# A change to a kernel

A Trainium2 kernel in raw Bass. Each change is traced through the code before it is run; then its result is given, and at the end why.

## The inputs

From the reference program:

~~~python
D_MODEL = 1024
BATCH = 1
SEQ = 512
DEPTH = 1
HEAD_DIM = 64
NSA_HEADS = 8
NSA_KV_GROUPS = 2
NSA_REP = NSA_HEADS // NSA_KV_GROUPS
SB_HEADS = 8
CMP_BLOCK = 32
CMP_STRIDE = 16
CMP_HIDDEN = 2 * HEAD_DIM
SEL_BLOCK = 64
SEL_TOPK = 8
WINDOW = 512
Q_BLOCK = 128
SEL_Q_CHUNK = 64
D_FF = -(-8 * D_MODEL // (3 * 256)) * 256
RMS_EPS = 1e-6
NEG_INF = -1e30
FORCE_PRIORITY = 1e4
ATTN_SCALE = 1.0 / math.sqrt(HEAD_DIM)
NSA_Q_DIM = NSA_HEADS * HEAD_DIM
NSA_KV_DIM = 6 * NSA_KV_GROUPS * HEAD_DIM
NSA_GATE_DIM = 3 * NSA_HEADS
SB_QKV_DIM = 3 * SB_HEADS * HEAD_DIM
MERGE_DIM = 2 * D_MODEL
D_IN = NSA_Q_DIM + NSA_KV_DIM + NSA_GATE_DIM + SB_QKV_DIM + MERGE_DIM
IN_SPLITS = (NSA_Q_DIM, NSA_Q_DIM + NSA_KV_DIM, NSA_Q_DIM + NSA_KV_DIM + NSA_GATE_DIM,
             NSA_Q_DIM + NSA_KV_DIM + NSA_GATE_DIM + SB_QKV_DIM)
PLE_DIM = 256
EPS = 1e-6
GM_WIDTH = 512
GM_GROUPS = 8
GM_CHUNK = 128
HG_HEADS = 4
HG_KEY = 128
HG_VAL = 128
HG_CHUNK = 64
HG_KW = HG_HEADS * HG_KEY
def setup_inputs(seed=0):
    out = dict(first_inputs(seed))
    for name, value in second_inputs(seed + 1).items():
        if name != "x":
            out[name + "_2"] = value
    return out
def setup_inputs(seed=0):
    import zlib
    import numpy as np
    out = dict(_drawn_inputs(seed))
    spreads = {}
    factors = {'cmp_pos_k': 53.061,
     'cmp_pos_v': 7.907,
     'gm_ln_g_2': 23.106,
     'gm_ln_b_2': 41.564,
     'hg_lb_param_2': 21.746,
     'g_ple_2': 6.163}
    for name, (base, spread) in spreads.items():
        noise = np.random.default_rng([zlib.crc32(name.encode()), seed]).standard_normal(out[name].shape)
        drawn = base * np.exp(spread * noise) if base else spread * noise
        out[name] = __import__('jax').numpy.asarray(drawn.astype(out[name].dtype))
    for name, factor in factors.items():
        out[name] = (out[name] * factor).astype(out[name].dtype)
    return out
~~~

## The kernel

This version passes the check below. Parts that the changes do not touch are left out, as marked.

~~~python
from contextlib import ExitStack, contextmanager
import numpy as np
import concourse.bass as bass
from concourse import mybir
ALU = mybir.AluOpType
ACT = mybir.ActivationFunctionType
AX = mybir.AxisListType
F32 = mybir.dt.float32
F32R = mybir.dt.float32r
I32 = mybir.dt.int32
U32 = mybir.dt.uint32
P = 128
D = 1024
KD = D // P
T = 512
NT = T // P
CH = 512
# ... lines 18 to 32 left out
CAP = 64
SPILL = 16
PAIRS = EXPERTS // 2
SLOTS = (PAIRS + SPILL) * P
NOBODY = 4 * T
RING = 4
LOW, HIGH = RING, RING + 1
U = CH
# ... lines 41 to 51 left out
        self.after = []
# ... lines 53 to 67 left out
def feature_tiles(w, c0, c1):
    return w[:, c0:c1].rearrange("(k p) n -> p k n", p=P)
class Build:
# ... lines 71 to 73 left out
        self.block = None
# ... lines 75 to 94 left out
    def sb(self, name, shape, dt=F32):
        return self.ctx.enter_context(self.nc.sbuf_tensor(name, shape, dt))
    def open_work(self):
        self.work = ExitStack()
        self.ctx.callback(self.close_work)
        self.w1flat, self.u_big, self.scr = (
            self.work.enter_context(self.nc.sbuf_tensor(f"{n}_{self.reopened}", [P, k * U], F32, side="right"))
            for n, k in (("w1flat", 8), ("u_big", 13), ("scr", 4)))
        self.reopened += 1
    def open_tail(self):
# ... lines 105 to 107 left out
        def take(name, units, dt=F32):
            return self.work.enter_context(self.nc.sbuf_tensor(f"{name}_tail", [P, units * U], dt, side="right"))
        self.w1flat = take("w1flat", 8)
# ... lines 111 to 124 left out
    def parts(self, name, shape):
        return self.area.enter_context(self.nc.sbuf_tensor(name, shape, F32R, side="right"))
# ... lines 127 to 130 left out
        self.block = None
    def sem(self, name):
        s = self.nc.alloc_semaphore(name=name)
        self.passing.append(s)
        return s
# ... lines 136 to 167 left out
    a, add = b.a, b.ch.add
# ... lines 169 to 207 left out
        b.c_merge2.append((gates, add(feature_tiles(a[up][0], 0, D), region=next(regions))))
# ... lines 209 to 222 left out
    b.ident = b.sb("ident", [P, P])
# ... lines 224 to 228 left out
    b.g1row = b.sb("g1row", [P, D])
    b.g2row = b.sb("g2row", [P, D])
    b.x_back = b.sem("x_back")
def stage_modulation(b):
# ... lines 233 to 238 left out
    loads, x_in, pool_done, cols, cols_out, silu, added, squared, var, root, inv, y_done, turned, raw, summed, mod, mul, ev_a, ev_d = (
# ... lines 240 to 244 left out
    with ExitStack() as ps_ctx:
        psv, psc = (ps_ctx.enter_context(nc.psum_tensor(f"op_{n}", [P, CH], F32)) for n in ("v", "c"))
        ps = [ps_ctx.enter_context(nc.psum_tensor(f"op_ps{i}", [P, CH], F32)) for i in range(4)]
        block = ps_ctx.enter_context(nc.Block())
# ... lines 249 to 342 left out
def stage_norm(b, name, mul, add, made=None, rows_out=None,
               residual_row=None, save=None):
    if made is not None or name in ("n2", "n3", "n4", "n5"):
# ... lines 346 to 348 left out
    sq_a, sq_d, var, root, inv, y_a, y_d, turned, ev_a, ev_d, passd = (
# ... lines 350 to 354 left out
        b.rows_saved, b.wr_in = b.sem("rows_saved"), b.sem("wr_in")
# ... lines 356 to 360 left out
    with ExitStack() as ps_ctx:
        ps = [ps_ctx.enter_context(nc.psum_tensor(f"{name}_ps{i}", [P, CH], F32)) for i in range(KD)]
        block = ps_ctx.enter_context(nc.Block())
# ... lines 364 to 438 left out
        mm = nc.tensor.matmul(ps, w[:, k, n0:n0 + P], hT[:, k, :], start=(k == 0), stop=(k == kt - 1))
    return mm
def product_rows(nc, ps, hT, t, w, kt, start=True, stop=True):
    for k in range(kt):
        mm = nc.tensor.matmul(ps, hT[:, k, t * P:t * P + P], w[:, k, :],
                              start=start and k == 0, stop=stop and k == kt - 1)
# ... lines 445 to 448 left out
    nc.tensor.matmul(ps, x[0], y[0], start=start, stop=False)
    nc.tensor.matmul(ps, x[0], y[1], start=False, stop=False)
    return nc.tensor.matmul(ps, x[1], y[0], start=False, stop=stop)
# ... lines 452 to 461 left out
        self.h_hi, self.h_lo, self.hi, self.lo, self.used = (
            b.sem(f"{name}_{n}") for n in ("h_hi", "h_lo", "w_hi", "w_lo", "w_used"))
# ... lines 464 to 493 left out
    def pe_T(self, pe, u, bank, done=None):
# ... lines 495 to 516 left out
        self.s_hi, self.w_hi, self.lo, self.used, self.scaled = (
            b.sem(f"{name}_{n}") for n in ("s_hi", "w_hi", "lo", "used", "scaled"))
# ... lines 519 to 564 left out
def stage_project1(b):
# ... lines 566 to 581 left out
    tiles += [(4, n * P, "T", b.skT[:, n, :]) for n in range(4)]
    tiles += [(5, t, "wide", b.sv[:, t, :]) for t in range(4)]
    NB = 6
    def directs(i):
        return sum(t[2] in ("rows", "gate") for t in tiles[:i + 1])
    b.acc2 = b.ring[:, 3]
    direct, ev_a, ev_d, cleared, bias_in, added = (b.sem(f"p1_{n}") for n in ("direct", "eva", "evd", "cleared", "bias", "added"))
    units, unit_of = [], []
    for i, (c, n0, kind, _) in enumerate(tiles):
# ... lines 591 to 594 left out
        elif kind in ("q", "T", "dup"):
            units.append((b.c_in[c], b.chunk(b.c_in[c])[:, :, n0:n0 + P], False))
    gates = [u for c in b.c_merge1[0][0] for u in units_T(b, c)]
    b.early = ExitStack()
# ... lines 599 to 601 left out
    with ExitStack() as ps_ctx:
        ps = [ps_ctx.enter_context(nc.psum_tensor(f"p1_ps{i}", [P, CH], F32)) for i in range(NB)]
        block = ps_ctx.enter_context(nc.Block())
# ... lines 605 to 624 left out
        def _(pe):
            for i, (c, n0, kind, _) in enumerate(tiles):
                if i >= NB and not (kind == "wide" and n0):
                    pe.wait_ge((ev_d, ev_a)[i % 2], (i - NB) // 2 + 1)
                bank = ps[i % NB]
# ... lines 630 to 655 left out
        def move(eng, copy, scaled, i, done):
            _, _, kind, dst = tiles[i]
            bank = ps[i % NB]
# ... lines 659 to 709 left out
def stage_compress(b):
# ... lines 711 to 725 left out
    st = b.small
    pool, sel, win, hsum, hact, kcp, kco, dchain, sc, scm, expd, shared, pt, pte, o, gsig, vz, kept = (
# ... lines 728 to 730 left out
    with ExitStack() as ps_ctx:
        def bank(n):
            return ps_ctx.enter_context(nc.psum_tensor(f"cmp_{n}", [P, CH], F32))
        ps_k, ps_h, ps_t, ps_s = bank("k"), bank("h"), [bank("t0"), bank("t1")], [bank("s0"), bank("s1")]
        ps_pos, ps_o, F = ps_t[0], [ps_k, ps_h, *ps_s], [bank("f0"), bank("f1")]
        block = ps_ctx.enter_context(nc.Block())
# ... lines 737 to 814 left out
        def _(dve):
# ... lines 816 to 831 left out
            for i in range(2):
                s = b.kvc[i].rearrange("p g (n m o) -> p o g m n", o=2, m=CMP_STRIDE // 2)
                pos = posT[:, i].rearrange("p (m o) -> p o m", o=2)
                for odd in range(2):
                    rows = slice(64 * odd, 64 * odd + 64)
# ... lines 837 to 849 left out
            for odd in range(2):
                rows = slice(64 * odd, 64 * odd + 64)
# ... lines 852 to 923 left out
def stage_attention(b):
# ... lines 925 to 945 left out
    zero = b.small[:, 41:42]
# ... lines 947 to 970 left out
    with ExitStack() as ps_ctx:
        def banks(n, k):
            return ps_ctx.enter_context(nc.psum_tensor(f"at_{n}", [P, k, CH], F32))
        ps_s = [banks(f"s{i}", 2) for i in range(2)]
        ps_t = banks("t", 2)
        ps_o = [banks(f"o{i}", 1) for i in range(2)]
        block = ps_ctx.enter_context(nc.Block())
# ... lines 978 to 1171 left out
def stage_merge(b, name, chunks, yaT, ybT, mT, x_load=None, h_wait=None):
# ... lines 1173 to 1180 left out
    st = b.steps = out1_steps(b, mT)
    with b.parts_area(), ExitStack() as ps_ctx:
        parts = Parts(b, name, units)
        ps_p, ps_g = ([ps_ctx.enter_context(nc.psum_tensor(f"{name}_{k}{i}", [P, CH], F32)) for i in range(2)] for k in "pg")
        block = b.block
# ... lines 1186 to 1271 left out
def stage_rows_out(b, name, srcT, chunks, gate_row=None):
    nc, a = b.nc, b.a
    kind = {"out1": "mod", "down": "twice", "out2": "rows"}[name]
# ... lines 1275 to 1278 left out
        b.arena_at = nc.sbuf_top
        b.reg_a_parts = nc.alloc_sbuf_tensor_at("h_high", [P, 8 * U], F32R, offset=b.reg_a_at)
        b.steps.slots += [arena_slot(b, 8, 18), arena_slot(b, 10, 22), arena_slot(b, 12, 14)]
    st = b.steps
    K = len(st.steps)
# ... lines 1284 to 1301 left out
        mul, add = b.mulcol[:, KD:2 * KD], b.modcol[:, 2 * KD:3 * KD]
    else:
        at = VAT["g_mix_2" if kind == "twice" else "g_ffn_2"]
        mul = b.vcol[:, at:at + KD]
    ready, added, eps_in, row_in, gained, sq, sqz, root, inv, made, turned, hi, lo, made32, unit_hi, ev_d, late = (
        b.sem(f"{name}_{n}") for n in ("ready", "added", "eps", "row", "gained", "sq", "sqz", "root", "inv", "made", "turned",
                                       "h_hi", "h_lo", "made32", "unit", "evd", "late"))
    if kind == "rows":
# ... lines 1310 to 1315 stand in the diff
        def turn_bank(t, k):
            return ps[k // 4 * NT + t][:, k % 4 * P:k % 4 * P + P]
# ... lines 1318 to 1336 left out
        def _(sp):
            if kind == "twice":
                sp.dma_start(row, a["norm_final_g"].partition_broadcast(P)).then_inc(row_in, 16)
            if kind == "rows":
                sp.wait_ge(b.wr_clear, 1)
                sp.dma_start(b.wr[:, :, 0:EGROUPS], feature_tiles(a["w_grp_2"][0], 0, EGROUPS)).then_inc(b.wr_in, 16)
                sp.dma_start(b.wr[:, :, EGROUPS:EGROUPS + EXPERTS], feature_tiles(a["w_exp_2"][0], 0, EXPERTS)).then_inc(b.wr_in, 16)
            b.load_until(sp, chunks[-1][-1] + 1 + RING)
            if kind == "rows":
# ... lines 1346 to 1348 left out
                for m in range(4):
                    load_expert(b, sp, m)
                for m, (_, _, c) in zip((4, 5), chunks):
# ... lines 1352 to 1357 stand in the diff
        @block.gpsimd
        def _(pool):
            if kind == "rows":
                pool.wait_ge(b.mx_stated, T // HG_CHUNK - 1)
            nc.gpsimd.memset(eps2, EPS * EPS).then_inc(eps_in, 1)
            nc.gpsimd.memset(eps, EPS).then_inc(eps_in, 1)
            if kind == "rows":
                nc.gpsimd.memset(b.wr, 0.0).then_inc(b.wr_clear, 1)
        @block.tensor
        def _(pe):
            for k in range(begin):
                pe.wait_ge(st.lo, 2 * (k + 1))
# ... lines 1370 to 1374 left out
                mm.then_inc(st.used, 1)
            def turn(t):
                pe.wait_ge(added, 2 * t + 2)
                pe.wait_ge(made, t + 1)
                for k in range(KD):
                    mm = nc.tensor.transpose(turn_bank(t, k), y[t][:, k * P:k * P + P], b.ident[:])
                    if k % 4 == 3:
                        mm.then_inc(turned, 1)
            for t in range(NT):
                for h in range(2):
                    for k in range(begin, K):
                        if t == 0 and h == 0:
                            pe.wait_ge(st.lo, 2 * (k + 1))
                        mm = st.products(ps[h * NT + t][:], k, t, h)
                    mm.then_inc(ready, 1)
# ... lines 1390 to 1395 stand in the diff
            for k in range(ahead, K):
                st.dve_gate(dve, k)
                st.dve_s(dve, k)
                st.dve_w(dve, k)
            if kind != "rows":
# ... lines 1401 to 1469 left out
        def _(act):
# ... lines 1471 to 1496 left out
            def split(t):
                for half in range(1 if kind == "rows" else 0, 2):
                    n = 2 * t + half
                    ks = range(4 * half, 4 * half + 4)
                    if kind == "mod":
                        act.wait_ge(made32, n + 1)
                        nc.scalar.copy(h_hi[:, 4 * half:4 * half + 4, t * P:t * P + P], h32[half]).then_inc(hi, 1)
# ... lines 1504 to 1510 left out
                    last.then_inc(hi, 1)
# ... lines 1512 to 1522 left out
            normed(3)
            for t in range(0 if kind == "twice" else 2, NT):
# ... lines 1525 to 1530 stand in the diff
def stage_ffn_up(b):
    nc = b.nc
    guT = b.s_ab[:, 0:KF * T].rearrange("p (k t) -> p k t", k=KF)
    silu, ev = (b.sem(f"up_{n}") for n in ("silu", "ev"))
    units = [(b.c_ffn[i // 2], b.chunk(b.c_ffn[i // 2], j)[:, :, i % 2 * P:i % 2 * P + P], i % 2 == 1 and j == 1)
             for i in range(KF) for j in range(2)]
    st = b.steps = down_steps(b, guT)
    with ExitStack() as ps_ctx:
        parts = Parts(b, "up", units, made=arena_parts(b))
        ps = [[ps_ctx.enter_context(nc.psum_tensor(f"up_ps{i}{j}", [P, CH], F32)) for j in range(2)] for i in range(4)]
        block = b.block
# ... lines 1542 to 1553 left out
        def _(act):
            for u in range(len(units)):
                parts.act_w(act, u + 1)
                if u % 2:
                    act.wait_ge(parts.used, u + 1)
# ... lines 1559 to 1577 left out
def stage_project2(b):
# ... lines 1579 to 1581 left out
    b.gu, b.gv, b.hqT, b.hfT, b.hi, b.hog = (four(4 * i, 4) for i in range(6))
# ... lines 1583 to 1595 left out
    with ExitStack() as ps_ctx:
        ps = [ps_ctx.enter_context(nc.psum_tensor(f"p2_ps{i}", [P, CH], F32)) for i in range(8)]
        block = b.block
# ... lines 1599 to 1606 left out
        def _(pe):
            for u in range(len(units)):
                bank = ps[u // 4 % 2 * 4:u // 4 % 2 * 4 + 4]
# ... lines 1610 to 1639 left out
def mixed_merge(b):
# ... lines 1641 to 1660 left out
    st, gs = b.small, b.small[:, 48:64]
# ... lines 1662 to 1678 left out
        block = b.block
# ... lines 1680 to 2021 left out
def early_product(nc, b, pe, ps, i):
    return product_rows(nc, ps[:], b.pT, i // 2, b.ple_w[:, :, i % 2 * CH:(i % 2 + 1) * CH], 2)
def keep_product(nc, b, ps, i):
    return nc.scalar.copy(b.pw_stage[i], ps[:])
def save_product(b, sp, i):
    sp.wait_ge(b.ple_out, i + 1)
    sp.dma_start(b.pw_dram[:, i * CH:(i + 1) * CH], b.pw_stage[i]).then_inc(b.pw_saved, 16)
def stage_router(b):
# ... lines 2030 to 2040 left out
    short, keep, listed = Area(b.u_big), Area(b.g1row), Area(b.g2row)
    b.slot = b.sb("slot", [P, 2 * NT], U32)
    b.weight = b.sb("weight", [P, 2 * NT])
    b.tok = b.sb("tok", [P, SLOTS // P], U32)
    b.tokf = b.sb("tokf", [P, SLOTS // P])
    b.tok_first = b.sb("tok_first", [P, 1], U32)
    b.key = b.sb("tok_key", [P, 2 * NT])
    b.share = b.sb("share", [P, SLOTS // P])
# ... lines 2049 to 2057 stand in the diff
    NE = EGROUPS + EXPERTS
    lgT, lg, tg, ohg = short.take(T), short.take(NT, NE), short.take(NT, EGROUPS), short.take(NT, EGROUPS)
    eg, sel, both, tt = short.take(NT, EGROUPS), short.take(NT, EXPERTS), short.take(NT + 1, EXPERTS), short.take(2 * NT, EXPERTS)
    (mg, pg, m1, m2, e2, r2, s1), at_rank = (short.take(NT) for _ in range(7)), short.take(2 * NT)
    before, join, zeros, io64 = short.take(P), short.take(NE), short.take(2 * P), short.take(CAP)
# ... lines 2063 to 2066 left out
    b.toks, b.entry = listed.take(2 * P), listed.take(2 * NT, 2)
    b.over, b.spf, b.slotf = listed.take(NT, EXPERTS), listed.take(SPILL), listed.take(2 * NT)
    b.X, b.Xi, b.B = (listed.take(EXPERTS) for _ in range(3))
# ... lines 2070 to 2099 stand in the diff
                nc.gpsimd.iota(out, pattern=pattern, base=base, channel_multiplier=cm,
                               allow_small_or_imprecise_dtypes=True).then_inc(pool, 1)
            iota(io32, [[1, EXPERTS]])
            for k in range(2):
                iota(b.entry[:, k * NT:(k + 1) * NT, 0], [[P, NT]], cm=1)
                iota(b.key[:, k * NT:(k + 1) * NT], [[P, NT]], cm=1, base=-NOBODY)
# ... lines 2106 to 2111 left out
            nc.gpsimd.memset(zeros, 0.0).then_inc(pool, 1)
# ... lines 2113 to 2115 left out
        def _(pe):
            pe.wait_ge(b.wr_in, 32)
            for k in range(KD):
# ... lines 2119 to 2136 stand in the diff
            nc.tensor.matmul(ps_r[:, 0:(NT + 1) * EXPERTS], before, both.rearrange("p t e -> p (t e)"),
                             start=True, stop=False, skip_group_check=True)
            for d in range(1, NT + 1):
                mm = nc.tensor.matmul(ps_r[:, d * EXPERTS:(NT + 1) * EXPERTS], b.ones[:],
# ... lines 2141 to 2166 stand in the diff
            def link(ins):
                n[0] += 1
                ins.then_inc(chain, 1)
                dve.wait_ge(chain, n[0])
# ... lines 2171 to 2179 left out
            nc.vector.tensor_tensor(join, b.ident[:, 0:NE], b.ident[:, 64:64 + NE], ALU.add).then_inc(joined, 1)
            dve.wait_ge(logits, 1)
            nc.vector.tensor_copy(lgT, ps_l[:]).then_inc(lg_out, 1)
            dve.wait_ge(pool, 10)
            dve.wait_ge(turned_in, 1)
# ... lines 2185 to 2187 left out
            nc.vector.tensor_tensor(eg, gl, wide(mg, EGROUPS), ALU.subtract).then_inc(expin, 1)
# ... lines 2189 to 2196 left out
            nc.vector.tensor_tensor(both[:, 0:NT, :], oh1, oh2, ALU.add).then_inc(masks, 1)
            nc.vector.tensor_tensor(e2, m2, m1, ALU.subtract).then_inc(expin, 1)
# ... lines 2199 to 2202 left out
            spread(b.key[:], 0).then_inc(placed, 1)
            dve.wait_ge(expd, 2)
# ... lines 2205 to 2209 left out
            spread(b.weight[:], 1).then_inc(placed, 1)
            nc.vector.tensor_copy(b.entry[:, :, 1], b.weight[:])
            dve.wait_ge(ranks, 1)
            link(nc.vector.tensor_copy(b.rank, ps_r[:, 0:(NT + 1) * EXPERTS].rearrange("p (t n) -> p t n", t=NT + 1)))
            for k in range(2):
                last = nc.vector.tensor_tensor(tt[:, k * NT:(k + 1) * NT, :], oh[:, k * NT:(k + 1) * NT, :], b.rank[:, 0:NT, :], ALU.mult)
            link(last)
            link(nc.vector.tensor_reduce(at_rank, tt, AX.X, ALU.add))
# ... lines 2218 to 2225 stand in the diff
    nc, X, Xi, A, B, over, rank = b.nc, b.X, b.Xi, b.A, b.B, b.over, b.rank[:, 0:NT, :]
    cnt, cmp_ = b.rank[:, NT, :], b.hmT.rearrange("p f s -> p (f s)").rearrange("p (a e) -> p a e", a=SPILL)
    link(nc.vector.tensor_scalar(X, cnt, float(CAP), None, ALU.is_gt))
    for more in range(CAP + P, T, P):
        link(nc.vector.scalar_tensor_tensor(out=X, in0=cnt, scalar=float(more), in1=X, op0=ALU.is_gt, op1=ALU.add))
    link(nc.vector.tensor_tensor_scan(out=Xi, data0=X, data1=X, initial=0.0, op0=ALU.add, op1=ALU.bypass))
    link(nc.vector.tensor_tensor(B, Xi, X, ALU.subtract))
    link(nc.vector.tensor_scalar(B, B, float(P), float(PAIRS * P - CAP), ALU.mult, ALU.add))
    link(nc.vector.tensor_tensor(B, B, A, ALU.subtract))
    link(nc.vector.tensor_scalar(over, rank, float(CAP), None, ALU.is_ge))
# ... lines 2236 to 2254 left out
    b.wbuf = ([b.s_ab[:, 0:8 * U], b.s_ab[:, 16 * U:24 * U]] + [b.ring[:, r] for r in free + last]
              + [b.s_ab[:, 8 * U:16 * U], b.reg_a[:], b.w1flat[:]])
# ... lines 2257 to 2270 left out
def load_expert(b, sp, m):
    view, dram = expert_matrix(b, m)
    sp.dma_start(view, dram).then_inc(b.wfull[m % len(b.wbuf)], 16)
# ... lines 2274 to 2284 left out
        mm = nc.tensor.transpose(ps[k // 4][:, k % 4 * P:k % 4 * P + P], xg[:, k::KD], ident)
# ... lines 2286 to 2310 left out
def weigh_high(nc, b, ps, share, halves=range(2)):
# ... lines 2312 to 2314 left out
def weigh_low(nc, b, ps, share, halves=range(2)):
# ... lines 2316 to 2328 left out
def stage_experts(b):
    nc, a = b.nc, b.a
    HOME = 2 * NT
    xfull, turned, xt, h1, h3, silu, hm, h_turned, hmt, y_done, high, low, places, picked, home, added = (
        b.sem(f"ex_{n}") for n in ("x", "turn", "xt", "h1", "h3", "silu", "hm", "hturn", "hmt", "y", "high", "low", "places",
                                   "picked", "home", "added"))
    b.last_in, slots_, scat, chain = b.sem("last_in"), b.sem("ex_slots"), b.sem("ex_scat"), b.sem("ex_chain")
    b.list_back, b.spilled = b.sem("list_back"), b.sem("ex_spilled")
    y_last, high_last, low_last = b.sem("ex_ylast"), b.sem("ex_highlast"), b.sem("ex_lowlast")
    w2_rest = [b.sem(f"ex_w2rest{j}") for j in range(2)]
    LAST = PAIRS - 1
    expert_work(b)
    pg = [b.wbuf[i].rearrange("p (k n) -> p k n", k=KD // 2) for i in (7, 8)]
    b.pw = b.wbuf[6].rearrange("p (t n) -> p t n", t=NT)
    b.frow = b.scr[:, U:3 * U]
    fin = Finish(b, pg)
    with ExitStack() as ps_ctx:
# ... lines 2346 to 2363 stand in the diff
                s, i, _ = W_ORDER[m - len(b.wbuf)]
                sp.wait_ge((h1, h3, y_done)[i], s + 1)
                if m < 6 * PAIRS - 2:
                    load_expert(b, sp, m)
            for g in range(2):
                for j in range(2):
                    m = W_AT[LAST, 2, j]
                    (view, dram), fs = expert_matrix(b, m), slice(g * KE // 2, (g + 1) * KE // 2)
                    sp.dma_start(view[:, fs, :], dram[:, fs, :]).then_inc(w2_rest[j] if g else b.wfull[m % len(b.wbuf)], 16)
            sp.wait_ge(h1, PAIRS)
            for i in range(2):
                sp.dma_start(pg[i], feature_tiles(a["w_pg_2"][0], 0, D)[:, i * KD // 2:(i + 1) * KD // 2, :]).then_inc(fin.pg_in[i], 16)
            sp.wait_ge(b.pw_saved, 16 * 2 * NT)
            sp.dma_start(b.frow, a["g_final_2"].partition_broadcast(P)).then_inc(fin.row_in, 16)
            sp.dma_start(b.wbuf[6], b.pw_dram).then_inc(fin.pw_in, 16)
            sp.wait_ge(y_done, LAST)
            sp.wait_ge(h3, PAIRS)
            spill.sync(sp, spill.count(sp))
            fin.sync(sp)
# ... lines 2383 to 2389 stand in the diff
                                                 bounds_check=T - 1, oob_is_err=False).then_inc(xfull, 16)
                else:
                    nc.gpsimd.indirect_dma_start(b.xg, None, b.rows_dram,
                                                 bass.IndirectOffsetOnAxis(b.tok_first[:], 0)).then_inc(xfull, 16)
                if s == 0:
                    nc.gpsimd.iota(b.place, pattern=[[1, T]], base=0, channel_multiplier=0,
# ... lines 2396 to 2401 stand in the diff
            spill.pool(pool, spill.count(pool))
        @block.tensor
        def _(pe):
            def turn(s):
                pe.wait_ge(xfull, 16 * (s + 1))
                turn_rows(nc, ps_x, b.xg, b.ident[:]).then_inc(turned, 1)
# ... lines 2408 to 2414 left out
            def back(s):
                pe.wait_ge(low, s + 1)
                pe.wait_ge(picked, s + 1)
                for i in range(HOME):
# ... lines 2419 to 2427 stand in the diff
                if s < PAIRS:
                    pe.wait_ge(xt, s + 1)
                    if s:
                        pe.wait_ge(silu, s)
# ... lines 2432 to 2437 stand in the diff
                        mm = nc.tensor.transpose(ps_t[:, f * P:(f + 1) * P], b.hm[:, f::KE], b.ident[:])
# ... lines 2439 to 2444 stand in the diff
                    pe.wait_ge(hmt, s)
                if 0 < s < PAIRS:
                    for h in range(2):
                        mm = pair(ps_y[h], s - 1, 2, range(KE), slice(h * CH, (h + 1) * CH))
                    mm.then_inc(y_done, 1)
# ... lines 2450 to 2457 stand in the diff
            spill.tensor(pe, n_spill)
            for g in range(2):
# ... lines 2460 to 2462 left out
                for h in range(2):
                    mm = pair(ps_y[h], LAST, 2, range(g * KE // 2, (g + 1) * KE // 2), slice(h * CH, (h + 1) * CH))
# ... lines 2465 to 2467 left out
            for i, bank in last_home:
# ... lines 2469 to 2471 left out
                send_home(nc, b, bank, i).then_inc(home, 1)
            fin.tensor(pe, lambda t: pe.wait_ge(added, HOME * LAST + (3, 4, 6, 8)[t]))
        @block.vector
        def _(dve):
            def x_in(s):
                dve.wait_ge(turned, s + 1)
                if s >= 2:
                    dve.wait_ge(h3, s - 1)
                rows_in(nc, b, b.xT[:, s % 2], ps_x).then_inc(xt, 1)
# ... lines 2481 to 2486 left out
            n = [0]
            def link(ins):
# ... lines 2489 to 2496 stand in the diff
                    n_spill = spill.count(dve)
                if s:
# ... lines 2499 to 2502 left out
                    nc.vector.tensor_tensor(b.hm, b.hs, ps_h3[:], ALU.mult).then_inc(hm, 1)
                if s >= 2:
                    add_all(s - 2)
                if s:
# ... lines 2507 to 2509 left out
                    nc.vector.tensor_copy(b.hmT, ps_t[:].rearrange("p (f s) -> p f s", f=KE)).then_inc(hmt, 1)
# ... lines 2511 to 2516 left out
                if 0 < s < PAIRS:
                    dve.wait_ge(high, s)
                    weigh_low(nc, b, ps_y, b.share[:, s - 1:s]).then_inc(low, 1)
            for h in range(2):
                dve.wait_ge(high_last, h + 1)
                weigh_low(nc, b, ps_y, b.share[:, LAST:PAIRS], [h]).then_inc(low_last, 1)
            def add_last(at):
                i, bank = last_home[at]
                dve.wait_ge(home, HOME * LAST + at + 1)
                add_home(nc, b, bank, i).then_inc(added, 1)
# ... lines 2527 to 2535 stand in the diff
                if s == 0:
                    act.wait_ge(b.pw_saved, 16 * 2 * NT)
                if s < PAIRS:
                    act.wait_ge(h1, s + 1)
# ... lines 2540 to 2542 left out
                if 0 < s < PAIRS:
# ... lines 2544 to 2546 left out
                    weigh_high(nc, b, ps_y, b.share[:, s - 1:s]).then_inc(high, 1)
            spill.scalar(act, n_spill)
            act.wait_ge(home, HOME * LAST)
            for h in range(2):
                act.wait_ge(y_last, h + 1)
                weigh_high(nc, b, ps_y, b.share[:, LAST:PAIRS], [h]).then_inc(high_last, 1)
# ... lines 2553 to 2555 left out
class Spill:
    def __init__(self, b, ps_x, ps_h, ps_y, ps_c):
        self.b, self.nc, self.ps_x, self.ps_h, self.ps_y, self.ps_c = b, b.nc, ps_x, ps_h, ps_y, ps_c
        self.ps_home = ps_x + ps_h + ps_c + ps_y
        (self.wfull, self.idx, self.go, self.xfull, self.turned, self.xt, self.h_done, self.silu, self.hm, self.y_done, self.high,
         self.l_turned, self.l_out, self.low, self.home, self.added, self.done) = (
            b.sem(f"sp_{n}") for n in ("w", "idx", "go", "x", "turn", "xt", "h", "silu", "hm", "y", "high", "lturn", "lout", "low",
# ... lines 2563 to 2645 left out
class Finish:
# ... lines 2647 to 2676 left out
    def act_w(self, act, u):
        act.wait_ge(self.pg_in[u % 4 // 2], 16)
        for k in range(2):
            v, g, hi, lo = self.weight(u, k)
            last = self.nc.scalar.activation(hi, v, ACT.Copy, scale=g)
        last.then_inc(self.w_hi, 1)
    def dve_w(self, dve, u):
        dve.wait_ge(self.w_hi, u + 1)
        for k in range(2):
            v, g, hi, lo = self.weight(u, k)
# ... lines 2687 to 2690 left out
    def tensor(self, pe, wait_added):
# ... lines 2692 to 2700 left out
        def product(u, t):
            i = u % 4
            for k in range(2):
                v, g, hi, lo = self.weight(u, k)
# ... lines 2705 to 2857 left out
def build(nc, a, out, stop=99):
    with ExitStack() as ctx:
        ctx.enter_context(nc.allow_non_contiguous_dma(reason="small vectors"))
        b = Build(nc, ctx, a, out)
        plan_weights(b)
        b.rows_dram = nc.dram_tensor("normed_rows", (T, D), F32).ap()
# ... lines 2864 to 2869 left out
        def vec(name, n=KD):
            return b.vcol[:, VAT[name]:VAT[name] + n]
# ... lines 2872 to 2876 left out
        def one_program(*parts):
            def run():
                with b.program():
                    for part in parts:
                        part()
            return run
        stages = [
# ... lines 2884 to 2890 left out
            one_program(lambda: block1_merge(b),
                        lambda: stage_rows_out(b, "out1", mT, b.c_out1, b.g1row)),
            b.fresh_sems,
            one_program(lambda: stage_ffn_up(b),
                        lambda: stage_rows_out(b, "down", guT, b.c_down, b.g2row)),
            b.fresh_sems,
            one_program(lambda: stage_project2(b),
                        lambda: stage_gmlp(b),
                        lambda: stage_hgrn(b),
# ... lines 2900 to 2908 stand in the diff
            lambda: stage_embedding(b),
            lambda: stage_final(b),
# ... lines 2911 to 2927 left out
~~~

## The check

Each version is built for the chip and then run in the instruction-level simulator with its race detector on. The run must end, and the outputs must be finite and agree with the reference within bounds. A version can fail by a data race, a semaphore race, a deadlock, NaN or inf, wrong values, a read of memory that it has not written, or a refusal by the build. The simulator fills memory that was never written with NaN and refuses most reads of bytes that still belong to an earlier tile.

## Change 1, to the kernel above

~~~diff
--- before.py
+++ after.py
@@ -1310,6 +1310,11 @@
         b.rows_saved, b.wr_in = [b.lasting_sem(f"rows_saved{i}") for i in range(3)], b.lasting_sem("wr_in")
         b.wr = b.g1row[:, U:2 * U].rearrange("p (k n) -> p k n", k=KD)
         b.wr_clear = b.sem("wr_clear")
+        b.ple_in, b.p_turned, b.p_moved = b.sem("ple_in"), b.sem("p_turned"), b.sem("p_moved")
+        area = nc.alloc_sbuf_tensor_at("ple_area", [P, 8 * U], F32, offset=b.arena_at + 18 * U * 4)
+        b.pT = area[:, 0:2 * U].rearrange("p (k t) -> p k t", k=2)
+        b.ple_w = area[:, 2 * U:6 * U].rearrange("p (k n) -> p k n", k=2)
+        b.prow = area[:, 6 * U:8 * U].rearrange("p (t n) -> p t n", t=NT)
     with ExitStack() as ps_ctx:
         ps = [ps_ctx.enter_context(nc.psum_tensor(f"{name}_ps{i}", [P, CH], F32)) for i in range(8)]
         block = b.block
@@ -1352,6 +1357,9 @@
                     r = b.ch.region[c]
                     sp.wait_ge(b.ring_used[r], b.ch.taken[r])
                     load_expert(b, sp, m)
+                sp.wait_ge(st.used, K - 2)
+                sp.dma_start(b.ple_w, feature_tiles(a["w_ple_2"][0], 0, D)).then_inc(b.ple_in, 16)
+                sp.dma_start(b.prow, a["p_2"][0, 0].rearrange("(t p) n -> p t n", p=P)).then_inc(b.ple_in, 16)
                 for t in range(NT):
                     sp.wait_ge(made, t + 1)
                     sp.dma_start(b.rows_dram[t * P:(t + 1) * P, :], y[t]).then_inc(b.rows_saved[max(t - 1, 0)], 16)
@@ -1390,6 +1398,14 @@
                 if t >= 2 and kind != "twice":
                     turn(t - 2)
             for t in range(0 if kind == "twice" else 2, NT):
+                if t == 2 and kind == "rows":
+                    pe.wait_ge(b.ple_in, 32)
+                    pe.wait_ge(ev_d, 1)
+                    pe.wait_ge(hi, 1)
+                    for k in range(2):
+                        for c in range(NT):
+                            mm = nc.tensor.transpose(ps[k * NT][:, c * P:c * P + P], b.prow[:, c, k * P:k * P + P], b.ident[:])
+                        mm.then_inc(b.p_turned, 1)
                 turn(t)
         @block.vector
         def _(dve):
@@ -1525,6 +1541,10 @@
                 split(t)
             if kind == "twice":
                 nc.scalar.activation(r1, ssx, ACT.Sqrt, scale=1.0 / D, bias=eps).then_inc(late, 1)
+            if kind == "rows":
+                for k in range(2):
+                    act.wait_ge(b.p_turned, k + 1)
+                    nc.scalar.copy(b.pT[:, k, :], ps[k * NT][:]).then_inc(b.p_moved, 1)
     if kind == "rows":
         b.arena_open.close()
         b.open_tail()
@@ -2049,9 +2069,6 @@
     b.spill = b.sb("spill", [P, SPILL + 1], I32)
     b.tok_dram = nc.dram_tensor("tok_list", (SLOTS, 2), F32).ap()
     b.pw_dram = nc.dram_tensor("pw_saved", (P, 8 * U), F32).ap()
-    b.ple_w = b.w1flat[:, 0:4 * U].rearrange("p (k n) -> p k n", k=2)
-    prow = b.w1flat[:, 4 * U:6 * U].rearrange("p (t n) -> p t n", t=NT)
-    b.pT = b.w1flat[:, 6 * U:8 * U].rearrange("p (k t) -> p k t", k=2)
     stage = nc.alloc_sbuf_tensor_at("pw_stage", [P, 4 * U], F32, offset=b.y_at)
     b.pw_stage = ([stage[:, i * U:(i + 1) * U] for i in range(4)] + [b.u_big[:, i * U:(i + 1) * U] for i in (6, 7)]
                   + [b.scr[:, i * U:(i + 1) * U] for i in (1, 2)])
@@ -2070,30 +2087,28 @@
     b.picks = listed.take(2 * NT, EXPERTS)
     io32, oh = b.io32, b.oh
     oh1, oh2 = oh[:, 0:NT, :], oh[:, NT:2 * NT, :]
-    pool = b.sem("ro_pool")
-    logits, joined, turned_in, lg_out, chain, expin, expd, ranks, masks, zero, lists, placed, p_in, p_turned, p_moved = (
+    pool = b.ro_pool = b.sem("ro_pool")
+    logits, joined, turned_in, lg_out, chain, expin, expd, ranks, masks, b.zero, lists, placed, b.listed = (
         b.sem(f"ro_{n}") for n in ("logits", "joined", "tlogits", "lgout", "chain", "expin", "expd", "ranks", "masks", "zero",
-                                   "lists", "placed", "pin", "pturn", "pmoved"))
+                                   "lists", "placed", "listed"))
     b.ple_done, b.ple_out, b.pw_saved = b.lasting_sem("ro_ple"), b.lasting_sem("ro_pleout"), b.lasting_sem("ro_pwsaved")
     with ExitStack() as ps_ctx:
-        ps_l, ps_lt, ps_r, ps_t = (ps_ctx.enter_context(nc.psum_tensor(f"ro_{n}", [P, CH], F32)) for n in ("l", "lt", "r", "t"))
-        ps_p = [ps_ctx.enter_context(nc.psum_tensor(f"ro_p{i}", [P, CH], F32)) for i in range(4)]
-        block = ps_ctx.enter_context(nc.Block())
+        p0, ps_l, ps_r, ps_t, p1, ps_lt, p2, p3 = (
+            ps_ctx.enter_context(nc.psum_tensor(f"ro_{n}", [P, CH], F32)) for n in ("p0", "l", "r", "t", "p1", "lt", "p2", "p3"))
+        ps_p = [p0, p1, p2, p3]
+        block = b.block
         @block.sync
         def _(sp):
-            sp.dma_start(prow, a["p_2"][0, 0].rearrange("(t p) n -> p t n", p=P)).then_inc(p_in, 16)
-            sp.dma_start(b.ple_w, feature_tiles(a["w_ple_2"][0], 0, D)).then_inc(p_in, 16)
             sp.wait_ge(b.rows_saved[0], 32)
             sp.wait_ge(b.rows_saved[1], 16)
             sp.wait_ge(b.rows_saved[2], 16)
             load_expert(b, sp, 6)
             sp.wait_ge(pool, 10)
-            sp.dma_start(b.tok_dram.rearrange("(b s) o -> b (s o)", s=P), zeros[0:SLOTS // P, :]).then_inc(zero, 16)
+            sp.dma_start(b.tok_dram.rearrange("(b s) o -> b (s o)", s=P), zeros[0:SLOTS // P, :]).then_inc(b.zero, 16)
             sp.wait_ge(logits, 1)
             load_expert(b, sp, 7)
             for i in range(4):
                 save_product(b, sp, i)
-            sp.wait_ge(zero, 16)
         @block.gpsimd
         def _(g):
             def iota(out, pattern, cm=0, base=0):
@@ -2119,18 +2134,12 @@
                 half = slice(64 * (k % 2), 64 * (k % 2) + 64)
                 mm = nc.tensor.matmul(ps_l[half, :], b.wr[:, k, :], b.hT[:, k, :], start=(k < 2), stop=(k >= KD - 2))
             mm.then_inc(logits, 1)
-            pe.wait_ge(p_in, 32)
-            for k in range(2):
-                for t in range(NT):
-                    mm = nc.tensor.transpose(ps_p[k][:, t * P:t * P + P], prow[:, t, k * P:k * P + P], b.ident[:])
-                mm.then_inc(p_turned, 1)
             pe.wait_ge(joined, 1)
             pe.wait_ge(lg_out, 1)
             for t in range(NT):
                 mm = nc.tensor.matmul(ps_lt[:, t * NE:(t + 1) * NE], lgT[:, t * P:t * P + P], join, start=True, stop=True)
             mm.then_inc(turned_in, 1)
-            pe.wait_ge(p_moved, 2)
-            for i in range(2):
+            for i in range(3):
                 early_product(nc, b, pe, ps_p[i], i).then_inc(b.ple_done, 1)
             pe.wait_ge(pool, 10)
             pe.wait_ge(masks, 1)
@@ -2141,26 +2150,25 @@
                                       both[:, 0:NT + 1 - d, :].rearrange("p t e -> p (t e)"),
                                       start=False, stop=(d == NT), skip_group_check=True)
             mm.then_inc(ranks, 1)
-            early_product(nc, b, pe, ps_p[2], 2).then_inc(b.ple_done, 1)
+            early_product(nc, b, pe, ps_p[3], 3).then_inc(b.ple_done, 1)
             pe.wait_ge(placed, 3)
             for i in range(2 * NT):
                 for j in range(2):
                     mm = nc.tensor.matmul(ps_t[64 * j:64 * j + 64, 0:2 * PAIRS], by_rank[:, i, :],
                                           values[:, i, j].rearrange("p v s -> p (v s)"), start=(i == 0), stop=(i == 2 * NT - 1))
             mm.then_inc(lists, 1)
-            early_product(nc, b, pe, ps_p[3], 3).then_inc(b.ple_done, 1)
+            for i, bank in ((4, p2), (5, p3)):
+                pe.wait_ge(b.ple_out, i - 1)
+                early_product(nc, b, pe, bank, i).then_inc(b.ple_done, 1)
         @block.scalar
         def _(act):
-            for k in range(2):
-                act.wait_ge(p_turned, k + 1)
-                nc.scalar.copy(b.pT[:, k, :], ps_p[k][:]).then_inc(p_moved, 1)
             act.wait_ge(expin, 1)
             nc.scalar.activation(eg, eg, ACT.Exp).then_inc(expd, 1)
             act.wait_ge(expin, 2)
             nc.scalar.activation(e2, e2, ACT.Exp).then_inc(expd, 1)
-            for i in range(4):
+            for i, bank in enumerate((p0, p1, p2, p3, p2, p3)):
                 act.wait_ge(b.ple_done, i + 1)
-                keep_product(nc, b, ps_p[i], i).then_inc(b.ple_out, 1)
+                keep_product(nc, b, bank, i).then_inc(b.ple_out, 1)
         @block.vector
         def _(dve):
             n = [0]
@@ -2218,8 +2226,8 @@
             nc.vector.tensor_tensor(by_rank, wide(at_rank, CAP), io64.unsqueeze(1).to_broadcast([P, 2 * NT, CAP]),
                                     ALU.is_equal).then_inc(placed, 1)
             dve.wait_ge(lists, 1)
-            nc.vector.tensor_scalar(b.tok_first[:], ps_t[:, 0:1], float(NOBODY), float(T - 1), ALU.add, ALU.min)
-            nc.vector.tensor_scalar(b.tok[:, 0:PAIRS], ps_t[:, 0:PAIRS], float(NOBODY), None, ALU.add)
+            nc.vector.tensor_scalar(b.tok_first[:], ps_t[:, 0:1], float(NOBODY), float(T - 1), ALU.add, ALU.min).then_inc(b.listed, 1)
+            nc.vector.tensor_scalar(b.tok[:, 0:PAIRS], ps_t[:, 0:PAIRS], float(NOBODY), None, ALU.add).then_inc(b.listed, 1)
             nc.vector.tensor_scalar(b.tokf[:, 0:PAIRS], ps_t[:, 0:PAIRS], float(NOBODY), None, ALU.add)
             nc.vector.tensor_copy(b.share[:, 0:PAIRS], ps_t[:, PAIRS:2 * PAIRS])
 def spill_slots(b, dve, link, slots_):
@@ -2346,18 +2354,20 @@
         ps_x, ps_y = ([ps_ctx.enter_context(nc.psum_tensor(f"ex_{n}{i}", [P, CH], F32)) for i in range(2)] for n in "xy")
         ps_h1, ps_h3, ps_t, ps_c = (ps_ctx.enter_context(nc.psum_tensor(f"ex_{n}", [P, CH], F32)) for n in ("h1", "h3", "t", "c"))
         ps_home = [ps_t, ps_c, ps_x[0], ps_x[1], ps_y[0], ps_y[1], ps_c, ps_x[0]]
-        ps_early = [ps_h3, ps_c, ps_y[0], ps_y[1]]
+        ps_early = {6: ps_y[0], 7: ps_t}
         last_home = [(0, ps_x[0]), (2, ps_x[1]), (1, ps_y[0]), (3, ps_y[1]), (4, ps_h1), (5, ps_h3), (6, ps_t), (7, ps_c)]
         spill = Spill(b, ps_x, [ps_h1, ps_h3], ps_y, [ps_t, ps_c])
         fin.banks = [ps_h1, ps_h3, ps_t, ps_c] + ps_x + ps_y
-        block = ps_ctx.enter_context(nc.Block())
+        block = b.block
         @block.sync
         def _(sp):
             for i in range(4, 2 * NT):
                 save_product(b, sp, i)
+            sp.wait_ge(h1, 1)
+            load_expert(b, sp, 9)
             sp.wait_ge(b.ple_done, 2 * NT)
             load_expert(b, sp, 8)
-            for m in range(len(b.wbuf), 6 * PAIRS):
+            for m in range(len(b.wbuf) + 1, 6 * PAIRS):
                 if m == 3 * len(b.wbuf):
                     sp.wait_ge(scat, 16 * 2 * NT)
                     sp.dma_start(b.toks[0:SLOTS // P, :], b.tok_dram.rearrange("(b s) o -> b (s o)", s=P)).then_inc(b.list_back, 16)
@@ -2383,7 +2393,10 @@
         @block.gpsimd
         def _(pool):
             nc.gpsimd.memset(fin.eps, EPS).then_inc(fin.eps_in, 1)
+            for saved, n in zip(b.rows_saved, (32, 16, 16)):
+                pool.wait_ge(saved, n)
             for s in range(PAIRS):
+                pool.wait_ge(b.listed, min(s + 1, 2))
                 if s:
                     pool.wait_ge(turned, s)
                     nc.gpsimd.indirect_dma_start(b.xg, None, b.rows_dram, bass.IndirectOffsetOnAxis(b.tok[:, s:s + 1], 0),
@@ -2396,6 +2409,7 @@
                                    allow_small_or_imprecise_dtypes=True).then_inc(places, 1)
                 if s == 1:
                     pool.wait_ge(slots_, 1)
+                    pool.wait_ge(b.zero, 16)
                     for i in range(2 * NT):
                         nc.gpsimd.indirect_dma_start(b.tok_dram, bass.IndirectOffsetOnAxis(b.slot[:, i:i + 1], 0),
                                                      b.entry[:, i, :], None).then_inc(scat, 16)
@@ -2419,9 +2433,12 @@
                     if i >= 6:
                         pe.wait_ge(added, HOME * s + i - 4)
                     send_home(nc, b, ps_home[i], i).then_inc(home, 1)
-            for i in range(4, 2 * NT):
-                early_product(nc, b, pe, ps_early[i - 4], i).then_inc(b.ple_done, 1)
+            def early(i):
+                if i == 7:
+                    pe.wait_ge(b.ple_out, 5)
+                early_product(nc, b, pe, ps_early[i], i).then_inc(b.ple_done, 1)
             turn(0)
+            early(6)
             for s in range(PAIRS + 1):
                 if s == PAIRS:
                     n_spill = spill.count(pe)
@@ -2432,6 +2449,8 @@
                     pair(ps_h1, s, 0, range(KD // 2), slice(0, CH))
                 if s:
                     pe.wait_ge(hm, s)
+                    if s == 1:
+                        pe.wait_ge(b.ple_out, 2 * NT)
                     if s >= 2:
                         pe.wait_ge(added, HOME * (s - 2) + 1)
                     for f in range(KE):
@@ -2439,6 +2458,8 @@
                     mm.then_inc(h_turned, 1)
                 if s < PAIRS:
                     pair(ps_h1, s, 0, range(KD // 2, KD), slice(0, CH)).then_inc(h1, 1)
+                if s == 0:
+                    early(7)
                 if s >= 2:
                     pe.wait_ge(added, HOME * (s - 1))
                 if s:
@@ -2450,8 +2471,6 @@
                 if s + 1 < PAIRS:
                     turn(s + 1)
                 if s < PAIRS:
-                    if s == 0:
-                        pe.wait_ge(b.ple_out, 2 * NT)
                     pair(ps_h3, s, 1, range(KD), slice(0, CH)).then_inc(h3, 1)
                 if 0 < s < PAIRS:
                     back(s - 1)
@@ -2489,8 +2508,10 @@
                 n[0] += 1
                 ins.then_inc(chain, 1)
                 dve.wait_ge(chain, n[0])
+            dve.wait_ge(b.zero, 16)
+            x_in(0)
+            dve.wait_ge(b.ro_pool, 12)
             spill_slots(b, dve, link, slots_)
-            x_in(0)
             dve.wait_ge(places, 1)
             for s in range(PAIRS + 1):
                 if s == PAIRS:
@@ -2527,9 +2548,9 @@
             fin.vector(dve, add_last)
         @block.scalar
         def _(act):
-            for i in range(4, 2 * NT):
+            for i in range(6, 2 * NT):
                 act.wait_ge(b.ple_done, i + 1)
-                keep_product(nc, b, ps_early[i - 4], i).then_inc(b.ple_out, 1)
+                keep_product(nc, b, ps_early[i], i).then_inc(b.ple_out, 1)
             for s in range(PAIRS + 1):
                 if s == PAIRS:
                     n_spill = spill.count(act)
@@ -2900,9 +2921,8 @@
                         lambda: stage_merge(b, "merge2", b.c_merge2, yT[1], yT[0], mT),
                         lambda: stage_rows_out(b, "out2", mT, b.c_out2)),
             b.fresh_sems,
-            lambda: stage_norm(b, "n4", vec("g_ffn_2"), None, rows_out=b.rows_dram),
-            lambda: stage_router(b),
-            lambda: stage_experts(b),
+            one_program(lambda: stage_router(b),
+                        lambda: stage_experts(b)),
             lambda: stage_spill(b),
             lambda: stage_combine(b),
             lambda: stage_norm(b, "n5", vec("g_ple_2"), None),
~~~

### Trace

1. Hunks in diff order.
 - Rows-out setup: semaphores `ple_in`, `p_turned`, `p_moved`; `ple_area` of 8U at `b.arena_at + 18 * U * 4`, split into `pT` 0-2U, `ple_w` 2-6U, `prow` 6-8U.
 - Rows-out SP: wait `st.used >= K - 2`, then two loads into the area.
 - Rows-out PE: eight transposes of `prow` into `ps[0]` and `ps[4]` before `turn(2)`.
 - Rows-out ACT: two copies into `b.pT`.
 - Router: the `w1flat` views go; `p_in`, `p_turned`, `p_moved` go; `b.ro_pool`, `b.zero`, `b.listed` appear; banks are reordered; `b.block` is used; six early products instead of four.
 - Experts: `b.block`; only early products 6 and 7 stay; expert 9 loads before 8; new waits on Pool and DVE; `x_in(0)` precedes `spill_slots`.
 - Stage list: `n4` goes; router and experts become one program.

2. The area. The printed arena slots `(8, 18)`, `(10, 22)`, `(12, 14)` are added for out1, not for the rows stage; the area is arena units 18 to 26. Can a step still be read there when SP writes? SP waits `st.used >= K - 2`. The visible `mm.then_inc(st.used, 1)` is in `for k in range(begin)`, and the later `for k in range(begin, K)` increments only `ready`. If `begin` is K - 2, the wait is met and steps K-2 and K-1 must sit in other slots. `begin` and the first slots are left out, so neither part closes nor fails here.

3. Rows-out banks. `turn_bank(t, k)` is `ps[k // 4 * NT + t]`, so `turn(0)` filled `ps[0]` and `ps[4]`. New PE waits are `ev_d >= 1` and `hi >= 1`. For rows, ACT's `split(0)` runs only half 1, thus `ps[4]`, and increments `hi`. DVE's half is `ps[0]`; its `ev_d` line is left out but fits. Turns 1 to 3 use `ps[1..3]` and `ps[5..7]`. ACT reads after `p_turned` 1 and 2. SP's loads are issued before its waits on `made`, so no cycle shows. The program end orders `pT` before the router reads it.

4. `n4` removed: does anything lose its writer? `stage_rows_out` already writes `rows_dram` from `y[t]`, and its mul is `g_ffn_2`; the router reads `b.hT`, filled by rows-out's halves. `stage_norm` treats `n4` in a branch whose body is left out. The printed lines lose no writer.

5. Bank aliasing without the barrier. The router allocates p0, l, r, t, p1, lt, p2, p3 as banks 0 to 7. Experts allocate x0, x1, y0, y1, h1, h3, t, c in the same order. Thus x0=p0, x1=l, y0=r, y1=t, h1=p1, h3=lt, ps_t=p2, ps_c=p3. The Trainium skill says two engines on one bank and quadrant at once raise an error, so each pair needs an order.
 - p0, p1: PE waits `ple_out >= 3` and then 4 before products 4 and 5, so keeps 0 to 3 are done before `turn(0)`.
 - l: `lg_out` is waited for. lt: DVE reads it ahead of `masks`, which PE awaits.
 - r: copied to `b.rank` through `link` before the third `placed`; PE waits `placed >= 3`, so `early(6)` into y0 follows that read.
 - t: DVE reads it for four instructions after `lists`. The first PE write to y1 is at s=1, behind `hm >= 1`, issued later on DVE's FIFO.
 - p2: product 4, keep 4 gives `ple_out` 5, and `early(7)` waits for 5.
 - p2, p3, y0 again: at s=1 PE waits `ple_out >= 8` before the transposes into ps_t, and ps_c and ps_y come later.

6. Product counts. `ple_done` runs i=0,1,2, then 3, then 4, 5, then 6, 7. ACT keeps p0, p1, p2, p3, p2, p3 in that order, then y0, ps_t. Product 4 overwrites p2, kept as i=2: `ple_out >= 3` covers it. Product 5 overwrites p3: `>= 4`. These agree.

7. Deadlock at s=0. SP stands in `save_product(7)` until `ple_out` 8. PE reaches `early(7)` after both halves of h1, which need experts 0 and 1, loaded earlier, and `xt >= 1`. DVE's `x_in(0)` needs `zero` 16 and `turned` 1; `zero` is issued by SP before its saves. ACT keeps 6 and 7 first, then waits `pw_saved` 128, which SP supplies. SP's `h1 >= 1` follows. No cycle.

8. `ro_pool >= 12`: is twelve reached? io32 gives 1, the k loop 4; zeros completes the ten that SP awaits before reading `zeros`, so the omitted lines before it hold four. Two more lines stand after it in the gap ahead of the tensor decorator. Twelve is consistent.

9. Expert 9 before 8: len(wbuf) is 9, so m=9 goes to `wbuf[0]` and `wfull[0]`, read by PE before `h1` 1. The loop starts at 10, so nothing loads twice. m=8 goes to `w1flat`, gated by `ple_done >= 8`, when PE has finished reading `ple_w` and `pT`.

10. Pool reads. The gather needs rows and tokens: Pool waits 32, 16, 16 on `rows_saved`, then `listed` 1 for `tok_first` and 2 for `tok`. The scatter waits `slots_` and `zero` 16, so the zero fill of `tok_dram` lands first.

11. Shared SBUF. Keeps 4 and 5 now write `u_big[6U:8U]` in the router's time. Could router scratch still be read there? `ple_done` 5 is on PE after every list matmul, and PE had `placed` 3, so DVE and PE are finished with scratch. `zeros` ends near column 1800 of `u_big`, if EGROUPS is about 8, clear of 6U. `x_in(0)` and `cmp_` follow `dve.wait_ge(b.zero, 16)`. The gather into `b.xg` awaits only `listed`; whether `xg` meets `zeros` depends on `expert_work`, left out. `memset(fin.eps)` has no wait, and its place is left out.

12. DVE hazards across the former boundary: `cnt` comes from the linked `b.rank` copy; `share` and `tokf` are read after further links have waited on later DVE increments. ACT reads `share` after a chain through `hm`.

13. Weighing: every printed bank, semaphore and order closes. The riskiest new access is the load into `ple_area` over arena slots, guarded by `sp.wait_ge(st.used, K - 2)`; next is the aliased PSUM, closed by `pe.wait_ge(b.ple_out, i - 1)` and `pe.wait_ge(b.ple_out, 2 * NT)`. No fault was found on printed lines. Forecast: passes, with a data race in the arena or in `xg` as the leading alternative.

Verdict before the run: it passes the check (chance of passing: 66 in 100).

### Result

The version passed the check.

## Why change 1 passed

A near version failed with a data race:

~~~text
RaceCondition: Single-core race (core 0)
READ(g1row) without proper synchronization with prior op WRITE(g1row) which is Pool instruction #64, but this READ is only synchronized with Pool instructions through #63.
Prior Instruction I-9696 :  PL Iota out=[dt.float32@g1row_set+48:[[1024, 128], [1, 32]]] pattern=[[64, 32]] base=0 channel_multiplier=0  update:S[ro_pool]++1
Current Instruction I-12227 : DVE TensorTensor wait:S[ex_chain]>=7 out=[dt.float32@g2row_set+488:[[1024, 128], [1, 32]]] in=[dt.float32@g2row_set+488:[[1024, 128], [1, 32]], dt.float32@g1row_set+48:[[1024, 128], [1, 32]]] op=AluOpType.subtract  update:S[ex_chain]++1
~~~

From that version to this one:

~~~diff
--- before.py
+++ after.py
@@ -2088,5 +2088,5 @@
     io32, oh = b.io32, b.oh
     oh1, oh2 = oh[:, 0:NT, :], oh[:, NT:2 * NT, :]
-    pool = b.sem("ro_pool")
+    pool = b.ro_pool = b.sem("ro_pool")
     logits, joined, turned_in, lg_out, chain, expin, expd, ranks, masks, b.zero, lists, placed, b.listed = (
         b.sem(f"ro_{n}") for n in ("logits", "joined", "tlogits", "lgout", "chain", "expin", "expd", "ranks", "masks", "zero",
@@ -2511,4 +2511,5 @@
             dve.wait_ge(b.zero, 16)
             x_in(0)
+            dve.wait_ge(b.ro_pool, 12)
             spill_slots(b, dve, link, slots_)
             dve.wait_ge(places, 1)
~~~

The weakest place is DVE's read of the router constant `A` in `spill_slots`, after router and experts became one program. `spill_slots` runs `link(nc.vector.tensor_tensor(B, B, A, ALU.subtract))`, and `A` is filled by a Pool iota whose line is left out. The only printed DVE wait on that semaphore in the router is `dve.wait_ge(pool, 10)`. The added `dve.wait_ge(b.ro_pool, 12)`, just before `spill_slots`, covers the Pool increments after the tenth too.

The near version lacks that wait, and its message names the pair: Iota I-9696 on `g1row_set+48`, updating `ro_pool`, against DVE I-12227. The latter waits `ex_chain` >= 7, which fits the printed links: X is 1, the three trips at 192, 320 and 448 make 4, `Xi` 5, `B` 6, the scale 7, then the subtraction of `A`. Its read was ordered with Pool only through #63, while the write is #64.

In the passing kernel before the change, `stage_router` had its own `nc.Block()` and `stage_experts` another; that boundary likely ordered the pair. The rule, an engine reading another's output must be synchronized with that engine's instructions through the one that wrote it, comes from the message; the Trainium skill says likewise that engines synchronize only through semaphores.

The trace in hindsight. The forecast was right, but the trace missed the deciding risk. Step 8 asked of `ro_pool >= 12` only "is twelve reached?" and never which read needs it. Step 12 went over DVE hazards across the former boundary, listing `cnt`, `share` and `tokf`, and left out `A`. Recounted, the steps hold, save that step 11's "awaits only `listed`" leaves out the `rows_saved` waits on Pool that step 10 itself lists.

Step 2 rested on left-out lines for `begin` and the slots; step 9's tie between `w1flat` and `ple_w`, now in `ple_area`, is not shown by printed lines; step 11 left `b.xg` and `fin.eps` open. The simulator pass settles these doubts for the race detector only; on the chip they are not run.

To carry over. When two blocks are merged into one program, list every buffer the first fills on one engine and the second reads on another, and check that the reader is synchronized with the writer's engine through the instruction that wrote it, not only through earlier ones.
